# Hybrid block: gated linear attention, S5 state space, gated feed-forward

A Trainium2 kernel in Tile, and a series of changes to it. Each change is traced through the code, then its result is given.

Weights stream in by DMA, are split into high and low F32R parts, and `mm3` forms a projection from three matmuls per tile into PSUM. `do_u` runs the S5 branch: `s5_b` copies a group's columns of `cpc` into `cp`, and `s5_tile` projects into `bu`, rotates, scans and reads out. `do_h` runs the linear attention: `hg_group` builds the decay-weighted score tile `S` level by level over `LEV`, with `f` holding prefix products and `SP` suffix products of the gates over spans of h, and `hg_cross` adds the cross-block and meta-token parts. The gated branches are then mixed and passed through the feed-forward. Tile derives the ordering from the accesses, and tiles of one tag share its slots.

## The inputs

The reference program's inputs, by name, type and shape:

~~~text
x: float32 [1, 256, 2048]
meta_tokens: float32 [16, 2048]
lb_logits: float32 [1, 1024]
norm_mix: float32 [1, 2048]
w_in: float32 [1, 2048, 5120]
hg_norm: float32 [1, 1024]
s5_lambda_re: float32 [1, 64, 64]
s5_lambda_im: float32 [1, 64, 64]
s5_log_step: float32 [1, 64]
s5_b_re: float32 [1, 64, 64, 16]
s5_b_im: float32 [1, 64, 64, 16]
s5_c_re: float32 [1, 64, 16, 64]
s5_c_im: float32 [1, 64, 16, 64]
s5_d: float32 [1, 1024]
w_glu: float32 [1, 1024, 1024]
b_glu: float32 [1, 1024]
s5_norm: float32 [1, 1024]
w_out: float32 [1, 2048, 2048]
norm_ffn: float32 [1, 2048]
w_ffn_gate: float32 [1, 2048, 5632]
w_ffn_up: float32 [1, 2048, 5632]
ffn_conv_w: float32 [1, 3, 5632]
ffn_conv_b: float32 [1, 5632]
w_ffn_down: float32 [1, 5632, 2048]
final_norm: float32 [2048]
~~~

## The kernel

This version passes the check below. Parts that the changes do not touch are left out, as marked.

~~~python
from contextlib import ExitStack
import numpy as np
import concourse.bass as bass
import concourse.tile as tile
from concourse import mybir
from concourse._compat import with_exitstack
F32 = mybir.dt.float32
F32R = mybir.dt.float32r
I32 = mybir.dt.int32
AF = mybir.ActivationFunctionType
ALU = mybir.AluOpType
PSUM = bass.MemoryType.PSUM
SEQ = 256
NM = 16
T = SEQ + NM
D = 2048
KD = D // 128
DH = 1024
NH = 8
NG = 64
NP = NG // 2
S5P = 64
S5H = 16
FF = 5632
KF = FF // 128
T0 = NM - 2
NPH = 4
TH = T // NPH
K0 = T0 // NPH
NK = TH - K0
NQ = T - T0
NS = NPH * NK
QS = NS - NQ
EPS = 1e-6
FLOOR = 1e-6
ORDER = "u0 h0 u1 h1 u2 h2 u3 h3 g0 g1 g2 g3"
U0 = 16
NWARM = 8
NWARM2 = 10
LATE = 1.003
LEV = [1, 2, 4, 8, 16, 32, 64]
MAGIC = 12582912.0
# ... lines 43 to 45 left out
TWO_PI = 6.283185307179586
# ... lines 47 to 49 left out
def constants():
    ident = np.eye(128, dtype=np.float32)
    masks = np.zeros((128, len(LEV), 64), np.float32)
    s = np.arange(128)
    for l, h in enumerate(LEV):
        t = np.array([b * 2 * h + h + j for b in range(128 // (2 * h)) for j in range(h)])
        masks[:, l, :] = (s[:, None] // (2 * h) == t[None, :] // (2 * h)) & (s[:, None] % (2 * h) < h)
    misc = np.zeros((128, 34), np.float32)
    misc[:, 7] = 1.0
    misc[:, 15] = (s // S5H) % 2 == 0
    misc[:, 16] = (s // S5H) % 2 == 1
    misc[:, 17] = (s != NM - 1)
    misc[:, 18:26] = (s[:, None] % 32 == np.arange(NH)) & (s[:, None] < 64)
    misc[:, 26:34] = s[:, None] // S5H == np.arange(8)
    return ident, masks.reshape(128, -1), misc
@with_exitstack
def hymba_kernel(ctx: ExitStack, tc: tile.TileContext, x, meta, lb_logits, norm_mix, w_in, hg_norm,
# ... lines 67 to 69 left out
    nc = tc.nc
    act, dve, pool, pe, sp = nc.scalar, nc.vector, nc.gpsimd, nc.tensor, nc.sync
    def fact(dst, src, func=AF.Identity, **kw):
        act.activation(out=dst, in_=src, func=func, **kw)
    def tt(dst, a, b, op, eng=dve):
        eng.tensor_tensor(out=dst, in0=a, in1=b, op=op)
    def ts(dst, a, s1, op0, s2=None, op1=None, eng=dve):
        if op1 is None:
            eng.tensor_scalar(out=dst, in0=a, scalar1=s1, scalar2=None, op0=op0)
        else:
            eng.tensor_scalar(out=dst, in0=a, scalar1=s1, scalar2=s2, op0=op0, op1=op1)
    def stt(dst, a, s, b, op0, op1, **kw):
        dve.scalar_tensor_tensor(out=dst, in0=a, scalar=s, in1=b, op0=op0, op1=op1, **kw)
    class pri:
        def __init__(self, off):
            self.off = int(off * 100000)
        def __enter__(self):
            tc.cur_priority += self.off
        def __exit__(self, *a):
            tc.cur_priority -= self.off
    MUL, ADD, SUB, MAX, MIN = ALU.mult, ALU.add, ALU.subtract, ALU.max, ALU.min
    const = ctx.enter_context(tc.tile_pool(name="const", bufs=1))
    xnp = ctx.enter_context(tc.tile_pool(name="xn", bufs=1))
    wrp = ctx.enter_context(tc.tile_pool(name="wr", bufs=3))
    wsp = ctx.enter_context(tc.tile_pool(name="ws", bufs=3))
    resp = ctx.enter_context(tc.tile_pool(name="res", bufs=1))
    ident = const.tile([128, 128], F32, name="ident")
    masks = const.tile([128, len(LEV), 64], F32, name="masks")
    misc = const.tile([128, 34], F32, name="misc")
    ones = const.tile([128, 128], F32, name="ones")
    onehot = misc[:, 0:15]
    def rsqrt(p, src, shape, scale, nm, eps=EPS, tags=None):
        tg = tags or (nm + "v", nm + "y", nm + "t")
        v = p.tile(shape, F32, tag=tg[0], name=nm + "v")
        y = p.tile(shape, F32, tag=tg[1], name=nm + "y")
        t = p.tile(shape, F32, tag=tg[2], name=nm + "t")
        ts(v, src, scale, MUL, eps, ADD)
        ts(t.bitcast(I32), v.bitcast(I32), 1, ALU.logical_shift_right)
        ts(y.bitcast(I32), t.bitcast(I32), -1, MUL, 0x5F3759DF, ADD)
        for _ in range(3):
            tt(t, y, y, MUL)
            stt(t, v, -0.5, t, MUL, MUL)
            stt(y, t, 1.5, y, ADD, MUL)
        return y
    def wload(src, parts=1):
        raw = wrp.tile([128, 2, 1024], F32, tag="raw", name="raw")
        if parts == 2:
            for a in range(2):
                sp.dma_start(out=raw[:, a].rearrange("p (a n) -> p a n", n=src.shape[2]), in_=src[:, 4 * a:4 * a + 4])
            return raw
        sp.dma_start(out=raw.rearrange("p a n -> p (a n)").rearrange("p (a n) -> p a n", n=src.shape[2]), in_=src)
        return raw
    early = []
    deps = []
    def wunit(src):
        with pri(-4):
            return wsplit(early.pop(0), (dve, pool), 2, deps.pop(0)) if early else wsplit(wload(src))
    def wsplit(raw, eng=(dve, dve), parts=1, dep=None):
        res = []
        n = 1024 // parts
        for hf in range(2):
            hi = wsp.tile([128, 1024], F32R, tag="whi", name="whi")
            lo = wsp.tile([128, 1024], F32R, tag="wlo", name="wlo")
            if dep is not None and dep[hf] is not None:
                act.copy(out=hi[:, 0:1], in_=dep[hf])
            for i in range(parts):
# ... lines 136 to 140 left out
    def colunit(w, k, c):
        return w[k * 1024:(k + 1) * 1024, c * 256:(c + 1) * 256].rearrange("(a p) n -> p a n", p=128)
    wpri = [1]
    def mm3(accs, units, rhs, n0, n1):
        last = len(units) - 1
        for ui, (u, k0) in enumerate(units):
            for hf, (hi, lo) in enumerate(u):
                for m in range(2):
                    for k in range(4):
# ... lines 150 to 154 left out
                        xh, xl = rhs(kt)
                        with pri(wpri[0]):
                            pe.matmul(accs[m], lh, xh[:, n0:n1], start=first, stop=False)
                            pe.matmul(accs[m], lh, xl[:, n0:n1], start=False, stop=False)
                            pe.matmul(accs[m], ll, xh[:, n0:n1], start=False, stop=end)
    xh = xnp.tile([128, KD, T], F32R, tag="xh", name="xh")
    xl = xnp.tile([128, KD, T], F32R, tag="xl", name="xl")
    vcol = const.tile([128, 100], F32, name="vcol")
    ccol = const.tile([128, 132], F32, name="ccol")
    V_LB, V_HG, V_D, V_BG, V_S5, V_FFN, V_CB = 0, 8, 16, 24, 32, 40, 56
    lbc = const.tile([128, 2, NH], F32, name="lbc")
    pmms = ExitStack()
    pmm = pmms.enter_context(tc.tile_pool(name="pmm", bufs=3, space=PSUM))
    pa = ExitStack()
    pbu = pa.enter_context(tc.tile_pool(name="pbu", bufs=1, space=PSUM))
    py = pa.enter_context(tc.tile_pool(name="py", bufs=1, space=PSUM))
    psc = pa.enter_context(tc.tile_pool(name="psc", bufs=1, space=PSUM))
    ptp = pa.enter_context(tc.tile_pool(name="ptp", bufs=1, space=PSUM))
    s5s_ = ExitStack()
    s5p = s5s_.enter_context(tc.tile_pool(name="s5", bufs=1))
    ogp = s5s_.enter_context(tc.tile_pool(name="og", bufs=1))
    prs = ExitStack()
    prm = prs.enter_context(tc.tile_pool(name="prm", bufs=1))
    xs = ExitStack()
    xin = xs.enter_context(tc.tile_pool(name="xin", bufs=1))
    tc.cur_priority -= 900000
    xt = [xin.tile([128, D], F32, name=f"x{b}") for b in range(2)]
    xm = xin.tile([NM, D], F32, name="xm")
    sca = ogp.tile([128, NH * NQ], F32, tag="gs", name="sca")
    scb = ogp.tile([128, NH * NQ], F32, tag="oT", name="scb")
    nrow = scb[0:KD, 256:384]
    xT = resp.tile([128, KD, T], F32, name="xT")
    hT = xT[:, :, T0:T]
    tc.cur_priority -= 900000
    sp.dma_start(out=ident, in_=c_ident)
    sp.dma_start(out=xm, in_=meta)
    HD = D // 2
    vrow = scb[0:100, 0:128]
    srow = scb[0:96, 128:256]
    lrow = prm.tile([96, 2], F32, name="lrow")
    crow = prm.tile([66, 2, 128], F32, name="crow")
    pool.dma_start(out=srow[0:32], in_=lam_re.rearrange("o (j g) p -> (o j) (g p)", g=2))
    pool.dma_start(out=srow[32:64], in_=lam_im.rearrange("o (j g) p -> (o j) (g p)", g=2))
    pool.dma_start(out=lrow[64:96], in_=log_step.rearrange("o (j g) -> (o j) g", g=2))
    r0 = 0
    for v, n in ((lb_logits, 8), (hg_norm, 8), (d_skip, 8), (b_glu, 8), (s5_norm, 8),
                 (norm_ffn, 16), (conv_b, KF)):
        pool.dma_start(out=vrow[r0:r0 + n, :], in_=v.rearrange("o (r c) -> (o r) c", c=128))
        r0 += n
    for b in range(2):
# ... lines 205 to 210 left out
    sp.dma_start(out=misc, in_=c_misc)
    sp.dma_start(out=masks, in_=c_masks.rearrange("p (l n) -> p l n", n=64))
    early.append(wload(colunit(w_in, 1, U0)))
    junk = xin.tile([128, D], mybir.dt.bfloat16, name="junk")
    junk2 = xin.tile([128, D], mybir.dt.bfloat16, name="junk2")
    epst = const.tile([128, 1], F32, name="epst")
    dve.memset(epst, EPS)
    def sqrt_rs(src, n, nm, p=prm):
        v, r, y, t = (p.tile([128, 1], F32, name=nm + c) for c in "vryt")
        fact(r[:n], src, AF.Sqrt, scale=1.0 / D, bias=epst[:n])
        ts(v[:n], src, 1.0 / D, MUL, EPS, ADD)
        dve.reciprocal(out=y[:n], in_=r[:n])
        stt(t[:n], y[:n], v[:n], y[:n], MUL, MUL)
        stt(y[:n], t[:n], -3.0, y[:n], ADD, MUL)
        return y[:n]
    def row_rs(a, n, parts, nm):
        ss = prm.tile([128, 2 * parts], F32, name=nm + "ss")
        tot = prm.tile([128, 1], F32, name=nm + "st")
        w = D // (2 * parts)
        for i in range(parts):
            c0, c1 = slice(2 * i * w, (2 * i + 1) * w), slice((2 * i + 1) * w, (2 * i + 2) * w)
            fact(junk[:n, c0], a[:, c0], AF.Square, accum_out=ss[:n, 2 * i:2 * i + 1])
            stt(junk2[:n, c1], a[:, c1], 1.0, a[:, c1], MUL, MUL, accum_out=ss[:n, 2 * i + 1:2 * i + 2])
        dve.tensor_reduce(out=tot[:n], in_=ss[:n], axis=mybir.AxisListType.X, op=ADD)
        return sqrt_rs(tot[:n], n, nm)
    warm = prm.tile([1, 1], F32, name="warm")
    dve.memset(warm, 1.0)
    fact(warm, warm, AF.Sqrt)
    wps = pmm.tile([128, 128], F32, tag="mm", name="wps")
    for _ in range(NWARM):
        pe.matmul(wps, ident, ident, start=True, stop=True)
    rbp = [pmm.tile([128, NM + 128], F32, tag="mm", name=f"rbp{b}") for b in range(2)]
    rbs = xin.tile([128, T], F32, name="rbs")
    def spread(r, n, ps):
        pe.matmul(ps, r.to_broadcast([n, 128]), ident[0:n, 0:n], start=True, stop=True)
    rm = row_rs(xm, NM, 1, "rm")
    rb = [None, None]
    for b in range(2):
# ... lines 249 to 258 left out
        for i in range(4):
            pp, tg = ((pbu, "bu"), (py, "y"), (psc, "sc"), (pbu, "bu"))[i]
            xps = pp.tile([128, 4, 128], F32, tag=tg, name="xps")
# ... lines 262 to 268 left out
        if b == 0:
            xps = ptp.tile([128, KD, NM], F32, tag="tp", name="xps")
# ... lines 271 to 273 left out
            gm = prm.tile([128, KD], F32, name="gm")
            gps = ptp.tile([128, KD], F32, tag="tp", name="gps")
# ... lines 276 to 280 left out
    for kt in range(KD):
        xn = xin.tile([128, T], F32, tag="xn", name="xn", bufs=4)
# ... lines 283 to 287 left out
    vps = ptp.tile([128, 100], F32, tag="tp", name="vps")
# ... lines 289 to 292 left out
    def st(nm, p=prm, tag=None):
        return p.tile([128, NP], F32, tag=tag or nm, name=nm)
    dve.tensor_copy(out=srow[64:96].rearrange("p (g q) -> p g q", g=2),
                    in_=lrow[64:96].unsqueeze(2).to_broadcast([32, 2, S5P]))
    sps = ptp.tile([128, 96], F32, tag="tp", name="sps")
# ... lines 298 to 336 left out
    pw = s5p.tile([128, 9, 2, NP], F32, name="pw")
# ... lines 338 to 367 left out
    le = prm.tile([128, NH], F32, name="le")
    lg = vcol[:, V_LB:V_LB + NH]
    tt(lz, lg, lg, SUB)
    lq = prm.tile([128, NH], F32, name="lq")
# ... lines 372 to 379 left out
    pt = st("pt", tag="s1")
    def square(d_, a_):
        stt(pt, pw[:, a_, 1], -2.0, pw[:, a_, 1], MUL, MUL)
        stt(pw[:, d_, 1], pw[:, a_, 0], 2.0, pw[:, a_, 1], MUL, MUL)
        ts(pw[:, d_, 0], pt, 1.0, ADD)
    for a_ in range(6):
        square(a_ + 1, a_)
    p2 = [prm.tile([128, 2, NP], F32, name=f"p2{i}") for i in range(2)]
# ... lines 388 to 392 left out
    a2 = s5p.tile([128, 2, NP], F32, name="a2")
    tt(a2, pw[:, 1], r2.unsqueeze(1).to_broadcast([128, 2, NP]), MUL)
    ew = s5p.tile([128, NP, 3, 17], F32, name="ew")
# ... lines 396 to 400 left out
    cpc = s5p.tile([128, NP, NPH, 2, S5H], F32, name="cpc")
# ... lines 402 to 404 left out
    for hb in range(2):
        for ri in range(2):
            tp = ptp.tile([128, 4, 128], F32, tag="tp", name="ctp")
# ... lines 408 to 424 left out
    fact(ew[:, :, 0, 16:17].rearrange("p j b -> p (j b)"), pw[:, 6, 1], AF.Copy, scale=-1.0)
    def c_kinds(hb):
        hs_ = slice(16 * hb, 16 * hb + 16)
        cv = cpc[:, hs_]
        for d_, s_, n, (ar, ai) in ((0, 3, 1, (zr, zi)), (1, 0, 1, (abr, xi)), (2, 0, 2, (a2[:, 0], a2[:, 1]))):
            t_ = [sca[:, 1024 * i:1024 * i + 512 * n].rearrange("p (j k r h) -> p j k r h", k=n, r=2, h=S5H)
                  for i in range(2)]
            for z, w in zip(t_, (ar, ai)):
                tt(z.rearrange("p j k r h -> p j (k r h)"), cv[:, :, s_:s_ + n].rearrange("p j k r h -> p j (k r h)"),
                   w[:, hs_].unsqueeze(2).to_broadcast([128, 16, 32 * n]), MUL)
            tt(cv[:, :, d_:d_ + n, 0], t_[0][:, :, :, 0], t_[1][:, :, :, 1], ADD)
            tt(cv[:, :, d_:d_ + n, 1], t_[0][:, :, :, 1], t_[1][:, :, :, 0], SUB)
    c_kinds(0)
    cpt = [s5p.tile([128, 4, NPH, 2, 2, S5H], F32, name=f"cp{i}") for i in range(2)]
    r4t = [s5p.tile([128, 2, 4, TH], F32, name=f"r4t{i}") for i in range(1)]
    for z_ in r4t + cpt:
        pool.memset(z_, 0.0)
    cps = ptp.tile([128, 132], F32, tag="tp", name="cps")
# ... lines 443 to 447 left out
    hgp = hgs.enter_context(tc.tile_pool(name="hg", bufs=1))
    s5ws = ExitStack()
    s5w = s5ws.enter_context(tc.tile_pool(name="s5w", bufs=2))
    ysb = s5p.tile([128, 8, NPH, TH], F32, name="ysb")
    def s5_b(j):
        js = slice(4 * j, 4 * j + 4)
        bp = s5w.tile([128, NPH, 2, 4, S5H], F32, tag="bp", name="bp", bufs=1)
        for ri, b in enumerate((b_re, b_im)):
            sp.dma_start(out=bp[:, 3, ri], in_=b[0, j * 8:(j + 1) * 8].rearrange("(j g) p h -> (g p) j h", g=2))
        for n, ar, ai in ((1, abr[:, js], xi[:, js]), (2, a2[:, 0, js], a2[:, 1, js])):
            src, dst = bp[:, 4 - n:4], bp[:, 4 - 2 * n:4 - n]
            t1 = s5w.tile([128, 2, 2, 4, S5H], F32, tag="bt1", name="bt1", bufs=1)
            t2 = s5w.tile([128, 2, 2, 4, S5H], F32, tag="bt2", name="bt2", bufs=1)
            for t, a in ((t1, ar), (t2, ai)):
                tt(t[:, 0:n].rearrange("p s r j h -> p (s r) j h"), src.rearrange("p s r j h -> p (s r) j h"),
                   a.unsqueeze(1).unsqueeze(3).to_broadcast([128, 2 * n, 4, S5H]), MUL, pool)
            f = lambda z, r: z[:, 0:n, r].rearrange("p s j h -> p s (j h)")
            tt(f(dst, 0), f(t1, 0), f(t2, 1), SUB, pool)
            tt(f(dst, 1), f(t1, 1), f(t2, 0), ADD, pool)
        cp = cpt[j % 2]
        for g in range(2):
            pr = slice(64 * g, 64 * g + 64)
            act.copy(out=cp[pr, :, :, :, g, :].rearrange("p j k r h -> p (j k r) h"),
                     in_=cpc[pr, js].rearrange("p j k r h -> p (j k r) h"))
        bt = s5w.tile([128, 4, 128], F32, tag="bt", name="bt", bufs=1)
        bq = s5w.tile([128, 2, 2, 2, S5H, NPH], F32, tag="bq", name="bq", bufs=1)
        for k in range(2):
            act.copy(out=bq[:, k].rearrange("p r i h s -> p (r i) h s"),
                     in_=bp[:, :, :, k:4:2].rearrange("p s r i h -> p (r i) h s"))
        tp = ptp.tile([128, 4, 128], F32, tag="tp", name="btp")
        for k in range(4):
            pe.transpose(tp[:, k], bq[:, k % 2, k // 2].rearrange("p i h s -> p (i h s)"), ident)
        act.copy(out=bt, in_=tp)
        ktp = ptp.tile([128, 3, S5H], F32, tag="tp", name="ktp")
        for ri in range(2):
            for q in range(4):
                pe.matmul(ktp[32 * q:32 * q + 32], cp[:, q, 0, ri].rearrange("p g h -> p (g h)"),
                          bp[:, 1:4, ri, q], start=(ri == 0), stop=(ri == 1), skip_group_check=True)
        kz = s5w.tile([128, 3, 128], F32, tag="kz", name="kz", bufs=1)
        kw = s5w.tile([128, 3, 8, S5H], F32, tag="bq", name="kw", bufs=1)
        tt(kw, ktp.unsqueeze(2).to_broadcast([128, 3, 8, S5H]),
           misc[:, 26:34].unsqueeze(1).unsqueeze(3).to_broadcast([128, 3, 8, S5H]), MUL)
        tp = ptp.tile([128, 3, 128], F32, tag="tp", name="kwp")
        for k in range(3):
            pe.transpose(tp[:, k], kw[:, k].rearrange("p g h -> p (g h)"), ident)
        act.copy(out=kz, in_=tp)
        return bt, kz, cp
    def s5_u(j, ps):
        pv = ps.rearrange("p (k s) -> p s k", s=NPH)
        act.copy(out=ysb[:, j], in_=pv)
    def s5_split(j):
        R = s5w.tile([128, 2, 2, TH], F32, tag="R", name="R")
        for q in range(4):
            h = 64 * (q // 2)
            for g in range(2):
                c = 32 * q + 16 * g
                sp.dma_start(out=R[h:h + 64, q % 2, g], in_=ysb[c:c + 16, j])
        return (R,)
    def s5_rot(j):
        W = s5w.tile([128, 3, 4, TH], F32, tag="W", name="W", bufs=1)
        P = s5w.tile([128, 2, 2, 4 * TH], F32, tag="P", name="P", bufs=1)
        js = slice(4 * j, 4 * j + 4)
        act.copy(out=W[:, :, :, 0:17], in_=ew[:, js].rearrange("p j c b -> p c j b"))
        for lv, n in ((7, 17), (8, 34)):
            c, sn = (pw[:, lv, i, js].unsqueeze(1).unsqueeze(3).to_broadcast([128, 2, 4, n]) for i in range(2))
            tmp, tmq = (P[:, i].rearrange("p b (j n) -> p b j n", j=4) for i in range(2))
            tt(tmp[:, :, :, 0:n], W[:, 0:2, :, 0:n], sn, MUL)
            tt(tmq[:, :, :, 0:n], W[:, 1:3, :, 0:n], c, MUL)
            tt(W[:, 1:3, :, n:2 * n], tmq[:, :, :, 0:n], tmp[:, :, :, 0:n], ADD)
            fact(W[:, 0, :, n:2 * n], W[:, 2, :, n:2 * n], AF.Copy, scale=-1.0)
        act.copy(out=r4t[0][:, :, :, 1:TH],
                 in_=r4[:, js].unsqueeze(1).unsqueeze(3).to_broadcast([128, 2, 4, TH - 1]))
        return W, P
    def s5_tile(j, R, bt, kz, cp):
        W, P = s5_rot(j)
        bu = pbu.tile([128, 2, 512], F32, tag="bu", name="bu")
        def project(ri, p, i, g):
            h, gr = slice(64 * i, 64 * i + 64), slice(64 * g, 64 * g + 64)
            return pe.matmul(bu[gr, i, (2 * ri + p) * TH:(2 * ri + p + 1) * TH], bt[h, 2 * ri + p, gr], R[h, p, g],
                             start=True, stop=True)
        parts = [(ri, p, i, g) for ri in range(2) for p in (1, 0) for i in (1, 0) for g in (1, 0)]
        with tc.issue_after(project(*parts[0]).ins):
            for a_ in parts[1:]:
                project(*a_)
        def rot(k):
            wv = W[:, 0:2, 2 * k:2 * k + 2] if k is not None else W[:, 0:2]
            n = 2 * TH if k is not None else 4 * TH
            return bass.AP(wv.tensor, wv.offset, [list(wv.ap[0]), [4 * TH, 2], [4 * TH, 2], [1, n]])
        for i in range(2):
            tt(P[:, :, :, 2 * i * TH:2 * (i + 1) * TH], rot(i),
               bu[:, i, 0:4 * TH].rearrange("p (r n) -> p r n", r=2).unsqueeze(1).to_broadcast([128, 2, 2, 2 * TH]), MUL)
        m = s5w.tile([128, 2, 4 * TH], F32, tag="m", name="m", bufs=1)
        tt(m, P[:, :, 0], P[:, :, 1], ADD)
        mf = m.rearrange("p r n -> p (r n)")
        dve.tensor_tensor_scan(out=mf, data0=r4t[0].rearrange("p r j k -> p (r j k)"),
                               data1=mf, initial=0.0, op0=MUL, op1=ADD)
        tt(P, rot(None), m.unsqueeze(1).to_broadcast([128, 2, 2, 4 * TH]), MUL)
        xo = s5w.tile([128, 2, 4, TH], F32, tag="xo", name="xo", bufs=1)
        tt(xo.rearrange("p r j k -> p r (j k)"), P[:, :, 0], P[:, :, 1], ADD)
        yps = py.tile([128, NPH, TH], F32, tag="y", name="yps")
        for k in range(3):
            pe.matmul(yps[:, k:3], kz[:, 2 - k], ysb[:, j, 0:3 - k], start=(k == 0), stop=False, skip_group_check=True)
        for p in (3, 0, 1, 2):
            o, c, n0 = (0, 0, 0) if p == 3 else (1, p + 1, 1)
            for ri in range(2):
                for q in range(4):
                    pe.matmul(yps[32 * q:32 * q + 32, p, n0:TH], cp[:, q, c, ri].rearrange("p g h -> p (g h)"),
                              xo[:, ri, q, 0:TH - n0], start=False, stop=(ri == 1), skip_group_check=True)
        stt(ysb[:, j], ysb[:, j], vcol[:, V_D + j:V_D + j + 1], yps, MUL, ADD)
        yv = ysb[:, j, :, K0:TH]
        gq = s5w.tile([128, NPH, NK], F32, tag="gq", name="gq", bufs=1)
        fact(gq, yv, AF.Square, scale=0.044715 ** 0.5)
        stt(gq, gq, 1.0, yv, ADD, MUL)
        fact(gq, gq, AF.Sigmoid, scale=2.0 * (2.0 / np.pi) ** 0.5)
        tt(yv, yv, gq, MUL)
    oT = ogp.tile([128, NH, NQ], F32, tag="oT", name="oT")
    gs = ogp.tile([128, NH, NQ], F32, tag="gs", name="gs")
    kts = [hgp.tile([128, 4, 128], F32, name=f"kt{i}") for i in range(2)]
    for k in kts:
        pool.memset(k, 0.0)
    def hg_f(h0, accs):
        f = hgp.tile([128, 2, T], F32, tag="PP", name="PP")
        k = hgp.tile([128, 2, T], F32, tag="k", name="k")
        for m in range(2):
            h = h0 + m
            fact(k[:, m], accs[m], AF.Sigmoid, scale=-1.0)
            fact(f[:, m], accs[m], AF.Sigmoid)
            fact(f[:, m], f[:, m], AF.Identity, scale=lbc[:, 1, h:h + 1], bias=lbc[:, 0, h:h + 1])
        ts(f, f, FLOOR, MAX)
        return f, k
    def hg_q(h0, accs):
        q = hgp.tile([128, 2, NQ], F32, tag="q", name="q")
        sg = hgp.tile([128, 2, NQ], F32, tag="sg", name="sg")
        for m in range(2):
            fact(sg[:, m], accs[m], AF.Sigmoid)
            stt(q[:, m], accs[m], lbc[:, 1, h0 + m:h0 + m + 1], sg[:, m], MUL, MUL)
        return q
    def hg_i(accs):
        iv = hgp.tile([128, 2, T], F32, tag="iv", name="iv")
        for m in range(2):
            act.copy(out=iv[:, m], in_=accs[m])
        tp = ptp.tile([128, 4, 128], F32, tag="tp", name="vtp")
        for m in range(2):
            for b in range(2):
                pe.transpose(tp[:, m * 2 + b], iv[:, m, NM + b * 128:NM + (b + 1) * 128], ident)
        v = hgp.tile([128, 4, 128], F32, tag="v", name="v")
        act.copy(out=v, in_=tp)
        tp = ptp.tile([128, 4, 128], F32, tag="tp", name="vtp")
        for m in range(2):
            pe.transpose(tp[0:NM, m], iv[:, m, 0:NM], ident)
        vm = hgp.tile([NM, 2, 128], F32, tag="vm", name="vm")
        act.copy(out=vm, in_=tp[0:NM, 0:2])
        return v, vm
    def hg_g(h0, accs):
        sg = hgp.tile([128, 2, NQ], F32, tag="sg", name="sg")
        for m in range(2):
            fact(sg[:, m], accs[m], AF.Sigmoid)
            stt(gs[:, h0 + m], accs[m], vcol[:, V_HG + h0 + m:V_HG + h0 + m + 1], sg[:, m], MUL, MUL)
    def hg_group(h0, f, k, q, v, vm):
        S = hgp.tile([128, 4, 128], F32, tag="S", name="S")
        SP = hgp.tile([128, 2, T], F32, tag="SP", name="SP")
        pool.memset(SP, 1.0)
        ps = psc.tile([128, 4, 128], F32, tag="sc", name="dps")
        for m in range(2):
            for b in range(2):
                pe.matmul(ps[:, m * 2 + b], k[:, m, NM + 128 * b:NM + 128 * (b + 1)],
                          q[:, m, 2 + 128 * b:2 + 128 * (b + 1)], start=True, stop=True)
        tt(S, ps, ident.unsqueeze(1).to_broadcast([128, 4, 128]), MUL)
        q4 = q[:, :, 2:NQ]
        for l, h in enumerate(LEV):
            nb = 256 // (2 * h)
            qh = hgp.tile([128, 2, nb, h], F32, tag="qh", name="qh", bufs=3)
            tt(qh, q4.rearrange("p m (n s t) -> p m n s t", s=2, t=h)[:, :, :, 1],
               f[:, :, NM:T].rearrange("p m (n s t) -> p m n s t", s=2, t=h)[:, :, :, 1], MUL)
            if h == 1:
                lhs = [k[:, m, NM + 128 * b:NM + 128 * (b + 1)] for m in range(2) for b in range(2)]
            else:
                kt = kts[l % 2]
                tt(kt.rearrange("p (m b) t -> p m (b t)", b=2).rearrange("p m (n s t) -> p m n s t", s=2, t=h)[:, :, :, 0],
                   k[:, :, NM:T].rearrange("p m (n s t) -> p m n s t", s=2, t=h)[:, :, :, 0],
                   SP[:, :, NM:T].rearrange("p m (n s t) -> p m n s t", s=2, t=h)[:, :, :, 0], MUL)
                lhs = [kt[:, i] for i in range(4)]
            ps = psc.tile([128, 4, 64], F32, tag="sc", name="lps")
            qf = qh.rearrange("p m n t -> p (m n t)")
            if h >= 32:
                for b0 in range(0, 128, 2 * h):
                    for i in range(4):
                        pe.matmul(ps[b0:b0 + h, i, 0:h], lhs[i][:, b0:b0 + h],
                                  qf[:, 64 * i + b0 // 2:64 * i + b0 // 2 + h], start=True, stop=True)
                    act.copy(out=S[b0:b0 + h, :, b0 + h:b0 + 2 * h], in_=ps[b0:b0 + h, :, 0:h])
            else:
                for i in range(4):
                    pe.matmul(ps[:, i], lhs[i], qf[:, 64 * i:64 * (i + 1)], start=True, stop=True)
                nb1 = 128 // (2 * h)
                mk = masks[:, l].bitcast(I32).rearrange("p (n t) -> p n t", t=h)
                dve.copy_predicated(
                    out=S.rearrange("p b (n s t) -> p b n s t", s=2, t=h)[:, :, :, 1],
                    mask=mk.unsqueeze(1).to_broadcast([128, 4, nb1, h]),
                    data=ps.rearrange("p b (n t) -> p b n t", t=h))
            t0 = 0 if 2 * h <= NM else NM
            fv = f[:, :, t0:T].rearrange("p m (n s t) -> p m n s t", s=2, t=h)
            sv = SP[:, :, t0:T].rearrange("p m (n s t) -> p m n s t", s=2, t=h)
            n = (T - t0) // (2 * h)
            tt(sv[:, :, :, 0], sv[:, :, :, 0], fv[:, :, :, 1, h - 1:h].to_broadcast([128, 2, n, h]), MUL)
            tt(fv[:, :, :, 1], fv[:, :, :, 1], fv[:, :, :, 0, h - 1:h].to_broadcast([128, 2, n, h]), MUL)
        return S, SP
    def hg_cross(h0, f, f15, k, q, v, vm, S, SP):
        kx = hgp.tile([128, 2, 128], F32, tag="qh", name="kx", bufs=3)
        tt(kx, k[:, :, NM:NM + 128], SP[:, :, NM:NM + 128], MUL)
        km = hgp.tile([128, 2, NM], F32, tag="km", name="km")
        tt(km, k[:, :, 0:NM], SP[:, :, 0:NM], MUL)
        qm = hgp.tile([128, 2, NQ], F32, tag="qm", name="qm")
        qx = hgp.tile([128, 2, 128], F32, tag="qh", name="qx", bufs=3)
        tt(qm[:, :, 2:130], q[:, :, 2:130], f[:, :, NM:NM + 128], MUL)
        tt(qx, q[:, :, 130:NQ], f[:, :, NM + 128:T], MUL)
        tt(qm[:, :, 130:NQ], qx, f[:, :, NM + 127:NM + 128].to_broadcast([128, 2, 128]), MUL)
        tt(qm[:, :, 0:1], q[:, :, 0:1], f15, MUL)
        dve.tensor_copy(out=qm[:, :, 1:2], in_=q[:, :, 1:2])
        ps = psc.tile([128, 2, 128], F32, tag="sc", name="xps")
        for m in range(2):
            pe.matmul(ps[:, m], kx[:, m], qx[:, m], start=True, stop=True)
        sx = hgp.tile([128, 2, 128], F32, tag="sx", name="sx")
        act.copy(out=sx, in_=ps)
        sm = hgp.tile([NM, 2, NQ], F32, tag="iv", name="sm")
        for m in range(2):
            ps = psc.tile([128, NQ], F32, tag="sc", name="mps")
            pe.matmul(ps[0:NM], km[:, m], qm[:, m], start=True, stop=True)
            act.copy(out=sm[:, m, 1:NQ], in_=ps[0:NM, 1:NQ])
            ts(sm[:, m, 0:1], ps[0:NM, 0:1], misc[0:NM, 17:18], MUL)
        for m in range(2):
            ps = psc.tile([128, NQ], F32, tag="sc", name="ops")
            pe.matmul(ps, vm[:, m], sm[:, m], start=True, stop=False)
            pe.matmul(ps[:, 2:130], v[:, 2 * m], S[:, 2 * m], start=False, stop=False)
            pe.matmul(ps[:, 130:NQ], v[:, 2 * m], sx[:, m], start=False, stop=False)
            pe.matmul(ps[:, 130:NQ], v[:, 2 * m + 1], S[:, 2 * m + 1], start=False, stop=True)
            act.copy(out=oT[:, h0 + m], in_=ps)
    def chunk(w, c, n0=0):
        units = [(wunit(colunit(w, k, c)), k * 8) for k in range(2)]
        accs = [pmm.tile([128, T - n0], F32, tag="mm", name="acc") for _ in range(2)]
        mm3(accs, units, lambda kt: (xh[:, kt], xl[:, kt]), n0, T)
        return accs
    def do_u(c):
        accs = chunk(w_in, 16 + c)
        with pri(-3):
            for m in range(2):
                s5_u(2 * c + m, accs[m])
        for m in range(2):
            s5_tile(2 * c + m, *s5_split(2 * c + m), *s5_b(2 * c + m))
        if c == 1:
            c_kinds(1)
    def do_h(g):
        accs = chunk(w_in, 4 + g)
        with pri(-3):
            f, k = hg_f(2 * g, accs)
            f15 = hgp.tile([128, 2, 1], F32, tag="f15", name="f15")
            dve.reciprocal(out=f15, in_=f[:, :, NM - 1:NM])
        accs = chunk(w_in, g, T0)
        with pri(-3):
            q = hg_q(2 * g, accs)
        accs = chunk(w_in, 8 + g)
        with pri(-3):
            v, vm = hg_i(accs)
        with pri(-2):
            S, SP = hg_group(2 * g, f, k, q, v, vm)
            hg_cross(2 * g, f, f15, k, q, v, vm, S, SP)
    def do_g(c):
        accs = chunk(w_in, 12 + c, T0)
        with pri(-3):
            hg_g(2 * c, accs)
    for o in ORDER.split():
# ... lines 718 to 720 left out
    tlp = tls.enter_context(tc.tile_pool(name="tl", bufs=1))
    gh = tlp.tile([128, 8, 2 * NS], F32R, name="gh")
    gl = gh[:, :, NS:2 * NS]
    gh = gh[:, :, 0:NS]
    def sp_view(a):
        return a.rearrange("p (s k) -> p s k", s=NPH)
    for j in range(8):
        yv = ysb[:, j, :, K0:TH]
        act.copy(out=sp_view(gh[:, j]), in_=yv)
        tt(sp_view(gl[:, j]), yv, sp_view(gh[:, j]).bitcast(F32), SUB)
    ssum = tlp.tile([128, NS], F32, name="ssum")
    for c in range(4):
        u = [(wunit(colunit(w_glu, 0, c)), 0)]
        accs = [pmm.tile([128, NS], F32, tag="mm", name="acc") for _ in range(2)]
        mm3(accs, u, lambda kt: (gh[:, kt], gl[:, kt]), 0, NS)
        with pri(-3):
            for m in range(2):
                j = 2 * c + m
                sg = tlp.tile([128, NS], F32, tag="sq", name="sgl", bufs=3)
# ... lines 740 to 742 left out
                sq = ssum if j == 0 else tlp.tile([128, NS], F32, tag="sq", name="sq", bufs=3)
# ... lines 744 to 746 left out
    s5s = py.tile([128, NS], F32, tag="y", name="s5s")
    with pri(LATE):
        pe.matmul(s5s, ones, ssum, start=True, stop=True)
    mh = xnp.tile([128, KD, T], F32R, tag="xh", name="mh")
    ml = xnp.tile([128, KD, T], F32R, tag="xl", name="ml")
    with pri(-2):
        hps = psc.tile([8, NQ], F32, tag="sc", name="hps")
        for h in range(NH):
            sq = hgp.tile([128, NQ], F32, tag="qh", name="sq", bufs=3)
# ... lines 756 to 758 left out
        hr2 = hgp.tile([40, NQ], F32R, tag="SP", name="hr2")
# ... lines 760 to 762 left out
        hsel = hgp.tile([40, NH], F32R, tag="f15", name="hsel")
        dve.tensor_copy(out=hsel, in_=misc[0:40, 18:26])
        for h in range(NH):
            tt(oT[:, h], oT[:, h], gs[:, h], MUL)
            bp = psc.tile([128, NQ], F32, tag="sc", name="bps")
# ... lines 768 to 772 left out
    for c in range(8):
        u = [(wunit(colunit(w_out, 0, c)), 0)]
        accs = [pmm.tile([128, NQ], F32, tag="mm", name="acc") for _ in range(2)]
# ... lines 776 to 793 left out
    pf = pfs.enter_context(tc.tile_pool(name="pf", bufs=5, space=PSUM))
    fip = ctx.enter_context(tc.tile_pool(name="fi", bufs=1))
    ffp = ctx.enter_context(tc.tile_pool(name="ff", bufs=1))
    f1s = ExitStack()
    f1p = f1s.enter_context(tc.tile_pool(name="f1", bufs=1))
    hsum = f1p.tile([128, NQ], F32, name="hsum")
    fh = fip.tile([128, KD, NQ], F32R, name="fh")
    fl = fip.tile([128, KD, NQ], F32R, name="fl")
    for c in range(8):
        u = [(wunit(colunit(w_out, 1, c)), 8)]
        accs = [pmm.tile([128, NQ], F32, tag="mm", name="acc") for _ in range(2)]
        mm3(accs, u, mixr, QS, NS)
        for m in range(2):
# ... lines 807 to 813 left out
            else:
                sq = f1p.tile([128, NQ], F32, tag="sq", name="sq", bufs=2)
                fact(sq, hT[:, kt], AF.Square)
                tt(hsum, hsum, sq, ADD)
    hs = pmm.tile([128, NQ], F32, tag="mm", name="hs")
# ... lines 819 to 821 left out
    rsb = const.tile([128, NQ], F32, name="rsb")
    dve.tensor_copy(out=rsb, in_=rh_)
    at = ffp.tile([128, KF, SEQ], F32, name="at")
    fw = f1p
    ffr = lambda kt: (fh[:, kt], fl[:, kt])
    for c in range(FF // 256):
        accs = [pf.tile([128, NQ], F32, tag="f", name="ga") for _ in range(2)]
        mm3(accs, [(wunit(colunit(w_gate, k, c)), k * 8) for k in range(2)], ffr, 0, NQ)
        for m in range(2):
            j = 2 * c + m
            a = fw.tile([128, NQ], F32, tag="a", name="a", bufs=2)
            b = fw.tile([128, SEQ], F32, tag="b", name="b", bufs=2)
# ... lines 834 to 840 left out
        accs = [pf.tile([128, NQ], F32, tag="f", name="ua") for _ in range(2)]
# ... lines 842 to 849 left out
    dp = ctx.enter_context(tc.tile_pool(name="dp", bufs=2))
    pd = ctx.enter_context(tc.tile_pool(name="pd", bufs=1, space=PSUM))
    gfin = dp.tile([128, D], F32, name="gfin", bufs=1)
    sp.dma_start(out=gfin, in_=final_norm.rearrange("(o n) -> o n", o=1).to_broadcast([128, D]))
    ts(gfin, gfin, -0.5, MUL)
    dps = [[pd.tile([128, 512], F32, name=f"d{t}{n}") for n in range(4)] for t in range(2)]
# ... lines 856 to 861 left out
    NT = 3
    thl = [xnp.tile([128, 2, D], F32R, tag=t, name="t" + t) for t in ("xh", "xl")]
    dhl = [dp.tile([128, D], F32R, name=f"dhl{i}", bufs=1) for i in range(2)]
    def act_split(j):
        ah = dp.tile([128, SEQ], F32R, tag="ah", name="ah", bufs=NT)
        al = dp.tile([128, SEQ], F32R, tag="al", name="al", bufs=NT)
        act.copy(out=ah, in_=at[:, j])
        tt(al, at[:, j], ah.bitcast(F32), SUB)
        return ah, al
    def down_mm(a, w, t, n, end):
        tk = slice(t * 128, (t + 1) * 128)
        (ah, al), (hi, lo) = a, w(n)
        pe.matmul(dps[t][n], ah[:, tk], hi, start=False, stop=False, skip_group_check=True)
        pe.matmul(dps[t][n], al[:, tk], hi, start=False, stop=False, skip_group_check=True)
        pe.matmul(dps[t][n], ah[:, tk], lo, start=False, stop=end, skip_group_check=True)
# ... lines 877 to 884 left out
    for i in range(NT):
        j = KF - NT + i
        with pri(-4):
            raw = wrp.tile([128, D], F32, tag="raw", name="raw")
# ... lines 889 to 895 left out
    for t in range(2):
        sacc = dp.tile([128, 4], F32, tag="sacc", name="sacc")
        obs = []
        for n in range(4):
            for i, (a, w) in enumerate(last):
                down_mm(a, w, t, n, i == NT - 1)
            jk = dp.tile([128, 512], mybir.dt.bfloat16, tag="jk", name="jk")
            fact(jk, dps[t][n], AF.Square, accum_out=sacc[:, n:n + 1])
            obs.append(dp.tile([128, 512], F32, tag="ob", name="ob", bufs=5))
            if n < 3:
                tt(obs[n], dps[t][n], gfin[:, n * 512:(n + 1) * 512], MUL)
        stot = dp.tile([128, 1], F32, tag="stot", name="stot")
# ... lines 908 to 921 left out
_INS = ['x', 'meta_tokens', 'lb_logits', 'norm_mix', 'w_in', 'hg_norm', 's5_lambda_re', 's5_lambda_im',
# ... lines 923 to 925 left out
def kernel(**inputs):
# ... lines 927 to 930 left out
    def add(name, a):
        arrays[name] = a
        args.append(nc.dram_tensor(name, a.shape, mybir.dt.from_np(a.dtype), kind="ExternalInput").ap())
# ... lines 934 to 938 left out
    args.append(nc.dram_tensor("out_0", (SEQ, D), F32, kind="ExternalOutput").ap())
# ... lines 940 to 944 left out
~~~

## The check

Each version is built for the chip and then run in the instruction-level simulator with its race detector on. The run must end, and the outputs must be finite and agree with the reference within bounds. A version can fail by a data race (a PSUM bank conflict among them), a semaphore race, a deadlock, NaN or inf, wrong values, a read of memory that it has not written, or a refusal by the build. The simulator fills memory that was never written with NaN and refuses most reads of bytes that still belong to an earlier tile. Tile gives a tile its slot at its first write; tiles of one tag take their slots in the order in which the code first writes them, while other ready work may be reordered; a deadlock over slots is found when the kernel is built.

## Change 1, to the kernel above

~~~diff
--- before.py
+++ after.py
@@ -39,6 +39,7 @@
 NWARM2 = 10
 LATE = 1.003
 LEV = [1, 2, 4, 8, 16, 32, 64]
+MBLK = 4
 MAGIC = 12582912.0
 LOG2E = 1.4426950408889634
 LN2_HI = 0.693359375
@@ -49,11 +50,12 @@
 PI2_C = TWO_PI - PI2_A - PI2_B
 def constants():
     ident = np.eye(128, dtype=np.float32)
-    masks = np.zeros((128, len(LEV), 64), np.float32)
+    masks = np.zeros((128, 5, 64), np.float32)
     s = np.arange(128)
-    for l, h in enumerate(LEV):
+    masks[:, 0:2] = ((s[:, None] // MBLK == s[None, :] // MBLK) & (s[:, None] <= s[None, :])).reshape(128, 2, 64)
+    for l, h in enumerate((4, 8, 16)):
         t = np.array([b * 2 * h + h + j for b in range(128 // (2 * h)) for j in range(h)])
-        masks[:, l, :] = (s[:, None] // (2 * h) == t[None, :] // (2 * h)) & (s[:, None] % (2 * h) < h)
+        masks[:, 2 + l, :] = (s[:, None] // (2 * h) == t[None, :] // (2 * h)) & (s[:, None] % (2 * h) < h)
     misc = np.zeros((128, 34), np.float32)
     misc[:, 7] = 1.0
     misc[:, 15] = (s // S5H) % 2 == 0
@@ -94,7 +96,7 @@
     wsp = ctx.enter_context(tc.tile_pool(name="ws", bufs=3))
     resp = ctx.enter_context(tc.tile_pool(name="res", bufs=1))
     ident = const.tile([128, 128], F32, name="ident")
-    masks = const.tile([128, len(LEV), 64], F32, name="masks")
+    masks = const.tile([128, 5, 64], F32, name="masks")
     misc = const.tile([128, 34], F32, name="misc")
     ones = const.tile([128, 128], F32, name="ones")
     onehot = misc[:, 0:15]
@@ -563,7 +565,8 @@
     oT = ogp.tile([128, NH, NQ], F32, tag="oT", name="oT")
     gs = ogp.tile([128, NH, NQ], F32, tag="gs", name="gs")
     kts = [hgp.tile([128, 4, 128], F32, name=f"kt{i}") for i in range(2)]
-    for k in kts:
+    S = hgp.tile([128, 4, 128], F32, name="S")
+    for k in kts + [S]:
         pool.memset(k, 0.0)
     def hg_f(h0, accs):
         f = hgp.tile([128, 2, T], F32, tag="PP", name="PP")
@@ -604,42 +607,52 @@
             fact(sg[:, m], accs[m], AF.Sigmoid)
             stt(gs[:, h0 + m], accs[m], vcol[:, V_HG + h0 + m:V_HG + h0 + m + 1], sg[:, m], MUL, MUL)
     def hg_group(h0, f, k, q, v, vm):
-        S = hgp.tile([128, 4, 128], F32, tag="S", name="S")
         SP = hgp.tile([128, 2, T], F32, tag="SP", name="SP")
         pool.memset(SP, 1.0)
+        def halves(a, h, t0=NM):
+            return a[:, :, t0 - (T - a.shape[2]):].rearrange("p m (n s t) -> p m n s t", s=2, t=h)
+        def widen(h):
+            t0 = 0 if 2 * h <= NM else NM
+            fv, sv = halves(f, h, t0), halves(SP, h, t0)
+            n = (T - t0) // (2 * h)
+            if h == 1:
+                act.copy(out=sv[:, :, :, 0], in_=fv[:, :, :, 1])
+            else:
+                tt(sv[:, :, :, 0], sv[:, :, :, 0], fv[:, :, :, 1, h - 1:h].to_broadcast([128, 2, n, h]), MUL)
+            tt(fv[:, :, :, 1], fv[:, :, :, 1], fv[:, :, :, 0, h - 1:h].to_broadcast([128, 2, n, h]), MUL)
+        widen(1)
+        widen(2)
+        kt = kts[0]
+        qt, rv = (hgp.tile([128, 2, 256], F32, tag=t_, name=n_) for t_, n_ in (("sg", "qt"), ("qm", "rv")))
+        dve.reciprocal(out=rv, in_=SP[:, :, NM:T])
+        tt(kt.rearrange("p (m b) t -> p m (b t)", b=2), k[:, :, NM:T], SP[:, :, NM:T], MUL)
+        tt(qt, q[:, :, 2:NQ], rv, MUL)
         ps = psc.tile([128, 4, 128], F32, tag="sc", name="dps")
         for m in range(2):
             for b in range(2):
-                pe.matmul(ps[:, m * 2 + b], k[:, m, NM + 128 * b:NM + 128 * (b + 1)],
-                          q[:, m, 2 + 128 * b:2 + 128 * (b + 1)], start=True, stop=True)
-        tt(S, ps, ident.unsqueeze(1).to_broadcast([128, 4, 128]), MUL)
-        q4 = q[:, :, 2:NQ]
-        for l, h in enumerate(LEV):
+                pe.matmul(ps[:, m * 2 + b], kt[:, m * 2 + b], qt[:, m, 128 * b:128 * (b + 1)], start=True, stop=True)
+        dve.copy_predicated(out=S, mask=masks[:, 0:2].bitcast(I32).rearrange("p a t -> p (a t)").unsqueeze(1)
+                            .to_broadcast([128, 4, 128]), data=ps)
+        for l, h in enumerate((4, 8, 16, 32, 64)):
             nb = 256 // (2 * h)
             qh = hgp.tile([128, 2, nb, h], F32, tag="qh", name="qh", bufs=3)
-            tt(qh, q4.rearrange("p m (n s t) -> p m n s t", s=2, t=h)[:, :, :, 1],
-               f[:, :, NM:T].rearrange("p m (n s t) -> p m n s t", s=2, t=h)[:, :, :, 1], MUL)
-            if h == 1:
-                lhs = [k[:, m, NM + 128 * b:NM + 128 * (b + 1)] for m in range(2) for b in range(2)]
-            else:
-                kt = kts[l % 2]
-                tt(kt.rearrange("p (m b) t -> p m (b t)", b=2).rearrange("p m (n s t) -> p m n s t", s=2, t=h)[:, :, :, 0],
-                   k[:, :, NM:T].rearrange("p m (n s t) -> p m n s t", s=2, t=h)[:, :, :, 0],
-                   SP[:, :, NM:T].rearrange("p m (n s t) -> p m n s t", s=2, t=h)[:, :, :, 0], MUL)
-                lhs = [kt[:, i] for i in range(4)]
+            tt(qh, halves(q, h)[:, :, :, 1], halves(f, h)[:, :, :, 1], MUL)
+            kt = kts[(l + 1) % 2]
+            tt(halves(kt.rearrange("p (m b) t -> p m (b t)", b=2), h)[:, :, :, 0],
+               halves(k, h)[:, :, :, 0], halves(SP, h)[:, :, :, 0], MUL)
             ps = psc.tile([128, 4, 64], F32, tag="sc", name="lps")
             qf = qh.rearrange("p m n t -> p (m n t)")
             if h >= 32:
                 for b0 in range(0, 128, 2 * h):
                     for i in range(4):
-                        pe.matmul(ps[b0:b0 + h, i, 0:h], lhs[i][:, b0:b0 + h],
+                        pe.matmul(ps[b0:b0 + h, i, 0:h], kt[:, i, b0:b0 + h],
                                   qf[:, 64 * i + b0 // 2:64 * i + b0 // 2 + h], start=True, stop=True)
                     act.copy(out=S[b0:b0 + h, :, b0 + h:b0 + 2 * h], in_=ps[b0:b0 + h, :, 0:h])
             else:
                 for i in range(4):
-                    pe.matmul(ps[:, i], lhs[i], qf[:, 64 * i:64 * (i + 1)], start=True, stop=True)
+                    pe.matmul(ps[:, i], kt[:, i], qf[:, 64 * i:64 * (i + 1)], start=True, stop=True)
                 nb1 = 128 // (2 * h)
-                mk = masks[:, l].bitcast(I32).rearrange("p (n t) -> p n t", t=h)
+                mk = masks[:, 2 + l].bitcast(I32).rearrange("p (n t) -> p n t", t=h)
                 dve.copy_predicated(
                     out=S.rearrange("p b (n s t) -> p b n s t", s=2, t=h)[:, :, :, 1],
                     mask=mk.unsqueeze(1).to_broadcast([128, 4, nb1, h]),
~~~

The change replaces the diagonal product and the two finest levels of hg_group with one masked product per MBLK block, built from kt and qt, and makes S a single tile zeroed once. Two things are to be checked: whether qt, scaled by the reciprocal of SP, stays finite and gives the right decay under the mask, and whether every element of S is correct for each group that reuses it.

`widen(1)` and `widen(2)` leave `SP[s]` as the product of the gates after s up to the end of its block of 4, three gates or fewer. `ts(f, f, FLOOR, MAX)` keeps each gate at 1e-6 or more, so `SP` is at least 1e-18 and `rv` at most 1e18. `kt` is a sigmoid times `SP`, so at most 1 with gates of at most 1. Against fp32's 3.4e38 this leaves a factor of 1e20 for `q` and the 128-term sum, so `ps` is finite even where the mask is zero. For s <= t in one block, `SP[s]` times `rv[t]` is the gates s+1 to t, and 1 on the diagonal. `masks[:, 0:2]` keeps exactly these pairs.

`pool.memset(k, 0.0)` zeroes `S` once. Each group then writes every pair s <= t of a 128 block: blocks of 4 by mask, h = 4, 8, 16 through `masks[:, 2 + l]` with indices 2 to 4 of 5, and h = 32, 64 by `act.copy`. Pairs with s > t lie in no mask and no copy and stay zero. Tile orders the next group's writes of `S` after the reads in `hg_cross`.

Verdict: it passes the check.

Result: the version passed the check.

## Change 2, on top of change 1

~~~diff
--- before.py
+++ after.py
@@ -39,7 +39,7 @@
 NWARM2 = 10
 LATE = 1.003
 LEV = [1, 2, 4, 8, 16, 32, 64]
-MBLK = 4
+MBLK = 8
 MAGIC = 12582912.0
 LOG2E = 1.4426950408889634
 LN2_HI = 0.693359375
@@ -50,10 +50,10 @@
 PI2_C = TWO_PI - PI2_A - PI2_B
 def constants():
     ident = np.eye(128, dtype=np.float32)
-    masks = np.zeros((128, 5, 64), np.float32)
+    masks = np.zeros((128, 4, 64), np.float32)
     s = np.arange(128)
     masks[:, 0:2] = ((s[:, None] // MBLK == s[None, :] // MBLK) & (s[:, None] <= s[None, :])).reshape(128, 2, 64)
-    for l, h in enumerate((4, 8, 16)):
+    for l, h in enumerate((8, 16)):
         t = np.array([b * 2 * h + h + j for b in range(128 // (2 * h)) for j in range(h)])
         masks[:, 2 + l, :] = (s[:, None] // (2 * h) == t[None, :] // (2 * h)) & (s[:, None] % (2 * h) < h)
     misc = np.zeros((128, 34), np.float32)
@@ -96,7 +96,7 @@
     wsp = ctx.enter_context(tc.tile_pool(name="ws", bufs=3))
     resp = ctx.enter_context(tc.tile_pool(name="res", bufs=1))
     ident = const.tile([128, 128], F32, name="ident")
-    masks = const.tile([128, 5, 64], F32, name="masks")
+    masks = const.tile([128, 4, 64], F32, name="masks")
     misc = const.tile([128, 34], F32, name="misc")
     ones = const.tile([128, 128], F32, name="ones")
     onehot = misc[:, 0:15]
@@ -624,16 +624,23 @@
         widen(2)
         kt = kts[0]
         qt, rv = (hgp.tile([128, 2, 256], F32, tag=t_, name=n_) for t_, n_ in (("sg", "qt"), ("qm", "rv")))
-        dve.reciprocal(out=rv, in_=SP[:, :, NM:T])
-        tt(kt.rearrange("p (m b) t -> p m (b t)", b=2), k[:, :, NM:T], SP[:, :, NM:T], MUL)
-        tt(qt, q[:, :, 2:NQ], rv, MUL)
+        h = MBLK // 2
+        ktv = kt.rearrange("p (m b) t -> p m (b t)", b=2)
+        for sd, a in ((0, SP), (1, f)):
+            av = halves(a, h)[:, :, :, sd]
+            dve.reciprocal(out=halves(rv, h)[:, :, :, sd], in_=av)
+        for sd, a in ((0, SP), (1, f)):
+            av, iv_ = halves(a, h)[:, :, :, sd], halves(rv, h)[:, :, :, sd]
+            tt(halves(qt, h)[:, :, :, sd], halves(q, h)[:, :, :, sd], (iv_, av)[sd], MUL)
+            tt(halves(ktv, h)[:, :, :, sd], halves(k, h)[:, :, :, sd], (av, iv_)[sd], MUL)
         ps = psc.tile([128, 4, 128], F32, tag="sc", name="dps")
         for m in range(2):
             for b in range(2):
                 pe.matmul(ps[:, m * 2 + b], kt[:, m * 2 + b], qt[:, m, 128 * b:128 * (b + 1)], start=True, stop=True)
         dve.copy_predicated(out=S, mask=masks[:, 0:2].bitcast(I32).rearrange("p a t -> p (a t)").unsqueeze(1)
                             .to_broadcast([128, 4, 128]), data=ps)
-        for l, h in enumerate((4, 8, 16, 32, 64)):
+        widen(h)
+        for l, h in enumerate((8, 16, 32, 64)):
             nb = 256 // (2 * h)
             qh = hgp.tile([128, 2, nb, h], F32, tag="qh", name="qh", bufs=3)
             tt(qh, halves(q, h)[:, :, :, 1], halves(f, h)[:, :, :, 1], MUL)
@@ -657,12 +664,7 @@
                     out=S.rearrange("p b (n s t) -> p b n s t", s=2, t=h)[:, :, :, 1],
                     mask=mk.unsqueeze(1).to_broadcast([128, 4, nb1, h]),
                     data=ps.rearrange("p b (n t) -> p b n t", t=h))
-            t0 = 0 if 2 * h <= NM else NM
-            fv = f[:, :, t0:T].rearrange("p m (n s t) -> p m n s t", s=2, t=h)
-            sv = SP[:, :, t0:T].rearrange("p m (n s t) -> p m n s t", s=2, t=h)
-            n = (T - t0) // (2 * h)
-            tt(sv[:, :, :, 0], sv[:, :, :, 0], fv[:, :, :, 1, h - 1:h].to_broadcast([128, 2, n, h]), MUL)
-            tt(fv[:, :, :, 1], fv[:, :, :, 1], fv[:, :, :, 0, h - 1:h].to_broadcast([128, 2, n, h]), MUL)
+            widen(h)
         return S, SP
     def hg_cross(h0, f, f15, k, q, v, vm, S, SP):
         kx = hgp.tile([128, 2, 128], F32, tag="qh", name="kx", bufs=3)
~~~

The change doubles MBLK to 8, scales the two halves of each block by SP and f or their reciprocals, and drops one mask and one level. Two things are to be checked: whether SP and f span exactly half a block when kt and qt are formed, and whether the mask index and the widen(h) calls match the levels that remain.

`widen(1)` and `widen(2)` run before the product, so `SP` and `f` span 4, and `h = MBLK // 2` is 4. First-half columns use `SP`, second-half columns use `f`, and any pair s <= t of a block gets the gates s+1 to t. The spans hold.

The mask tile has 4 entries; `masks[:, 2 + l]` reads 2 and 3 for h = 8 and 16. `widen(h)` after the product runs with h = 4, then each level widens itself. These match too.

What remains is range. A gate can be as small as `FLOOR` = 1e-6. At the last row of a block `f` is four gates, so `kt` = k/f reaches 1e24; at the first column `SP` is three gates, so `qt` = q/SP reaches 1e18. `pe.matmul` pairs every row with every column before any mask, and this pair reaches 1e42. The Trainium skill, "TensorE: Matmul & The Clock Gate", gives FP32 accumulation, which ends at 3.4e38. `ps`, named `dps`, holds infinities. The mask is zero there, so `S` on a chip would be unharmed; the check refuses the value.

Verdict: it produces NaN or inf.

Result: the version produced NaN or inf.

~~~text
NonfiniteError: dps_1391 has 311 nonfinite elements, 0.47454833984375%
~~~

## Change 3, on top of change 1

~~~diff
--- before.py
+++ after.py
@@ -624,9 +624,15 @@
         widen(2)
         kt = kts[0]
         qt, rv = (hgp.tile([128, 2, 256], F32, tag=t_, name=n_) for t_, n_ in (("sg", "qt"), ("qm", "rv")))
-        dve.reciprocal(out=rv, in_=SP[:, :, NM:T])
-        tt(kt.rearrange("p (m b) t -> p m (b t)", b=2), k[:, :, NM:T], SP[:, :, NM:T], MUL)
-        tt(qt, q[:, :, 2:NQ], rv, MUL)
+        h = MBLK // 2
+        ktv = kt.rearrange("p (m b) t -> p m (b t)", b=2)
+        for sd, a in ((0, SP), (1, f)):
+            av = halves(a, h)[:, :, :, sd]
+            dve.reciprocal(out=halves(rv, h)[:, :, :, sd], in_=av)
+        for sd, a in ((0, SP), (1, f)):
+            av, iv_ = halves(a, h)[:, :, :, sd], halves(rv, h)[:, :, :, sd]
+            tt(halves(qt, h)[:, :, :, sd], halves(q, h)[:, :, :, sd], (iv_, av)[sd], MUL)
+            tt(halves(ktv, h)[:, :, :, sd], halves(k, h)[:, :, :, sd], (av, iv_)[sd], MUL)
         ps = psc.tile([128, 4, 128], F32, tag="sc", name="dps")
         for m in range(2):
             for b in range(2):
@@ -657,12 +663,7 @@
                     out=S.rearrange("p b (n s t) -> p b n s t", s=2, t=h)[:, :, :, 1],
                     mask=mk.unsqueeze(1).to_broadcast([128, 4, nb1, h]),
                     data=ps.rearrange("p b (n t) -> p b n t", t=h))
-            t0 = 0 if 2 * h <= NM else NM
-            fv = f[:, :, t0:T].rearrange("p m (n s t) -> p m n s t", s=2, t=h)
-            sv = SP[:, :, t0:T].rearrange("p m (n s t) -> p m n s t", s=2, t=h)
-            n = (T - t0) // (2 * h)
-            tt(sv[:, :, :, 0], sv[:, :, :, 0], fv[:, :, :, 1, h - 1:h].to_broadcast([128, 2, n, h]), MUL)
-            tt(fv[:, :, :, 1], fv[:, :, :, 1], fv[:, :, :, 0, h - 1:h].to_broadcast([128, 2, n, h]), MUL)
+            widen(h)
         return S, SP
     def hg_cross(h0, f, f15, k, q, v, vm, S, SP):
         kx = hgp.tile([128, 2, 128], F32, tag="qh", name="kx", bufs=3)
~~~

The change builds kt and qt separately for each half of an MBLK block, from SP in one half and f in the other, and calls widen(h) at the end of each level. Two things are to be checked: whether the products in SP and f have the span that each half needs when kt and qt are formed, and whether widen(h) equals the lines it replaces.

`h = MBLK // 2` is 2, so each half of a block has two columns. `widen(1)` and `widen(2)` have already run, so `f` and `SP` span 4, a whole block. In the last row `f` is four gates and in the first column `SP` is three. The halves needed spans of 2, at most two gates and one. With gates at `FLOOR` = 1e-6, `kt` = k/f reaches 1e24 and `qt` = q/SP reaches 1e18.

`widen(h)` is the removed code: `halves` starts at `t0` for tiles of T columns, h is 4 or more in the loop, and the two `tt` keep their order. That place holds.

`pe.matmul` forms every pair of a 128 block, so the last row of a block meets a first column at 1e42, past fp32's 3.4e38, and `ps`, named `dps`, becomes infinite. A second fault follows: row 0 with column 2 takes `SP[0]` times `f[2]`, six gates where gates 1 and 2 are due, so `S` would be wrong on a chip as well. The infinity is met first, because the matmul writes `ps` before `copy_predicated` fills `S`.

Verdict: it produces NaN or inf.

Result: the version produced NaN or inf.

~~~text
NonfiniteError: dps_1391 has 1391 nonfinite elements, 2.12249755859375%
~~~

## Change 4, on top of change 1

This one passes the check and is taken as given; a later change starts from it.

~~~diff
--- before.py
+++ after.py
@@ -657,12 +657,7 @@
                     out=S.rearrange("p b (n s t) -> p b n s t", s=2, t=h)[:, :, :, 1],
                     mask=mk.unsqueeze(1).to_broadcast([128, 4, nb1, h]),
                     data=ps.rearrange("p b (n t) -> p b n t", t=h))
-            t0 = 0 if 2 * h <= NM else NM
-            fv = f[:, :, t0:T].rearrange("p m (n s t) -> p m n s t", s=2, t=h)
-            sv = SP[:, :, t0:T].rearrange("p m (n s t) -> p m n s t", s=2, t=h)
-            n = (T - t0) // (2 * h)
-            tt(sv[:, :, :, 0], sv[:, :, :, 0], fv[:, :, :, 1, h - 1:h].to_broadcast([128, 2, n, h]), MUL)
-            tt(fv[:, :, :, 1], fv[:, :, :, 1], fv[:, :, :, 0, h - 1:h].to_broadcast([128, 2, n, h]), MUL)
+            widen(h)
         return S, SP
     def hg_cross(h0, f, f15, k, q, v, vm, S, SP):
         kx = hgp.tile([128, 2, 128], F32, tag="qh", name="kx", bufs=3)
~~~

## Change 5, on top of change 4

~~~diff
--- before.py
+++ after.py
@@ -630,16 +630,23 @@
         ps = psc.tile([128, 4, 128], F32, tag="sc", name="dps")
         for m in range(2):
             for b in range(2):
-                pe.matmul(ps[:, m * 2 + b], kt[:, m * 2 + b], qt[:, m, 128 * b:128 * (b + 1)], start=True, stop=True)
-        dve.copy_predicated(out=S, mask=masks[:, 0:2].bitcast(I32).rearrange("p a t -> p (a t)").unsqueeze(1)
-                            .to_broadcast([128, 4, 128]), data=ps)
-        for l, h in enumerate((4, 8, 16, 32, 64)):
+                pe.matmul(ps[:, m * 2 + b], k[:, m, NM + 128 * b:NM + 128 * (b + 1)],
+                          q[:, m, 2 + 128 * b:2 + 128 * (b + 1)], start=True, stop=True)
+        tt(S, ps, ident.unsqueeze(1).to_broadcast([128, 4, 128]), MUL)
+        q4 = q[:, :, 2:NQ]
+        for l, h in enumerate(LEV):
             nb = 256 // (2 * h)
             qh = hgp.tile([128, 2, nb, h], F32, tag="qh", name="qh", bufs=3)
-            tt(qh, halves(q, h)[:, :, :, 1], halves(f, h)[:, :, :, 1], MUL)
-            kt = kts[(l + 1) % 2]
-            tt(halves(kt.rearrange("p (m b) t -> p m (b t)", b=2), h)[:, :, :, 0],
-               halves(k, h)[:, :, :, 0], halves(SP, h)[:, :, :, 0], MUL)
+            tt(qh, q4.rearrange("p m (n s t) -> p m n s t", s=2, t=h)[:, :, :, 1],
+               f[:, :, NM:T].rearrange("p m (n s t) -> p m n s t", s=2, t=h)[:, :, :, 1], MUL)
+            if h == 1:
+                lhs = [k[:, m, NM + 128 * b:NM + 128 * (b + 1)] for m in range(2) for b in range(2)]
+            else:
+                kt = kts[l % 2]
+                tt(kt.rearrange("p (m b) t -> p m (b t)", b=2).rearrange("p m (n s t) -> p m n s t", s=2, t=h)[:, :, :, 0],
+                   k[:, :, NM:T].rearrange("p m (n s t) -> p m n s t", s=2, t=h)[:, :, :, 0],
+                   SP[:, :, NM:T].rearrange("p m (n s t) -> p m n s t", s=2, t=h)[:, :, :, 0], MUL)
+                lhs = [kt[:, i] for i in range(4)]
             ps = psc.tile([128, 4, 64], F32, tag="sc", name="lps")
             qf = qh.rearrange("p m n t -> p (m n t)")
             if h >= 32:
@@ -650,9 +657,9 @@
                     act.copy(out=S[b0:b0 + h, :, b0 + h:b0 + 2 * h], in_=ps[b0:b0 + h, :, 0:h])
             else:
                 for i in range(4):
-                    pe.matmul(ps[:, i], kt[:, i], qf[:, 64 * i:64 * (i + 1)], start=True, stop=True)
+                    pe.matmul(ps[:, i], lhs[i], qf[:, 64 * i:64 * (i + 1)], start=True, stop=True)
                 nb1 = 128 // (2 * h)
-                mk = masks[:, 2 + l].bitcast(I32).rearrange("p (n t) -> p n t", t=h)
+                mk = masks[:, l].bitcast(I32).rearrange("p (n t) -> p n t", t=h)
                 dve.copy_predicated(
                     out=S.rearrange("p b (n s t) -> p b n s t", s=2, t=h)[:, :, :, 1],
                     mask=mk.unsqueeze(1).to_broadcast([128, 4, nb1, h]),
~~~

The change restores the identity-masked diagonal product and the loop over all of LEV in hg_group, keeping the lines above them and the existing masks table. Two things are to be checked: whether masks[:, l] holds the mask of level h wherever copy_predicated reads it, and whether f and SP hold products over spans of h on entry to each level.

`masks` still has 5 entries: 0 and 1 are the two column halves of the block mask for MBLK = 4, and 2 to 4 belong to h = 4, 8, 16. The loop over `LEV` reads `masks[:, l]`. At l = 2, 3, 4 the level is 4, 8, 16 and the entry fits. At l = 0 the level is 1, where column 1 stands for t = 3 and needs row 2; entry 0 has rows 0 and 1 there. So `S[2, 3]` keeps the zero that the product with `ident` left, and `S[0, 3]` and `S[1, 3]` take products with the wrong decay. At h = 2, entry 1 marks rows 64 to 127 for columns that begin at t = 2.

`widen(1)` and `widen(2)` stand before the loop, so `f` and `SP` enter level 1 with spans of 4. Writing a for the gates, `qh` at t = 1 uses a0 a1 where a1 is due. Then `widen(1)` runs again, copies a0 a1 into `SP[0]`, and makes `f[1]` a0 a0 a1. Later levels and `hg_cross` inherit these products. The repeated factors are gates of at most 1, so values stay finite: the output is wrong, from the masks at the two finest levels and the decays at every level.

Verdict: it gives wrong values.

Result: the version gave wrong values.

~~~text
output 0 (1, 256, 2048): relative error 6.475e-01 (under 2e-2 is asked for); farthest at (0, 127, 722): -569.2078857421875 for 416.9123229980469
~~~

## Change 6, to the kernel above

~~~diff
--- before.py
+++ after.py
@@ -521,14 +521,14 @@
     def s5_tile(j, R, bt, kz, cp):
         W, P = s5_rot(j)
         bu = pbu.tile([128, 2, 512], F32, tag="bu", name="bu")
-        def project(ri, p, i, g):
-            h, gr = slice(64 * i, 64 * i + 64), slice(64 * g, 64 * g + 64)
-            return pe.matmul(bu[gr, i, (2 * ri + p) * TH:(2 * ri + p + 1) * TH], bt[h, 2 * ri + p, gr], R[h, p, g],
-                             start=True, stop=True)
-        parts = [(ri, p, i, g) for ri in range(2) for p in (1, 0) for i in (1, 0) for g in (1, 0)]
-        with tc.issue_after(project(*parts[0]).ins):
-            for a_ in parts[1:]:
-                project(*a_)
+        for ri in range(2):
+            for p in range(2):
+                for i in range(2):
+                    h = slice(64 * i, 64 * i + 64)
+                    for g in range(2):
+                        gr = slice(64 * g, 64 * g + 64)
+                        pe.matmul(bu[gr, i, (2 * ri + p) * TH:(2 * ri + p + 1) * TH], bt[h, 2 * ri + p, gr], R[h, p, g],
+                                  start=True, stop=True)
         def rot(k):
             wv = W[:, 0:2, 2 * k:2 * k + 2] if k is not None else W[:, 0:2]
             n = 2 * TH if k is not None else 4 * TH
@@ -693,8 +693,6 @@
                 s5_u(2 * c + m, accs[m])
         for m in range(2):
             s5_tile(2 * c + m, *s5_split(2 * c + m), *s5_b(2 * c + m))
-        if c == 1:
-            c_kinds(1)
     def do_h(g):
         accs = chunk(w_in, 4 + g)
         with pri(-3):
~~~

The change issues the bu projection matmuls of s5_tile from plain nested loops without tc.issue_after, and removes the c_kinds(1) call from do_u. Two things are to be checked: whether every element of cpc that s5_b copies into cp has been written for all j, and whether the bu matmuls give the same result in the new order, each with start=True.

`c_kinds(hb)` works on `hs_ = slice(16 * hb, 16 * hb + 16)` of `cpc` and makes kinds 0, 1 and 2 there and remakes kind 3: kind 0 out of kind 3, kind 1 out of kind 0, kinds 2 and 3 out of kinds 0 and 1 with `a2`. `c_kinds(0)` covers indices 0 to 15; the removed `c_kinds(1)` covered 16 to 31. `s5_b(j)` copies `cpc[pr, js]` with all `NPH` = 4 kinds, where `js` is `slice(4 * j, 4 * j + 4)`. For j = 0 to 3 that ends at 15. `ORDER` reaches u2, whose first tile is j = 4, with indices 16 to 19, and there the call that made kinds 0 to 2 is gone.

Each `bu` matmul writes its own place: partitions by `g`, bank by `i`, columns by `2 * ri + p`, up to 4 * 68 = 272 of 512. The Trainium skill, "PSUM — Partial Sum Buffer", states that a first matmul clears status bits, not data, and overwrites its outputs. Nothing accumulates across these 16 matmuls, so their order does not matter.

The `act.copy` from `cpc` into `cp` at j = 4 therefore reads bytes that were never written.

Verdict: it reads memory that it has not written, or goes out of bounds.

Result: the version read memory that it had not written, or went out of bounds.

~~~text
RuntimeError: Attempt to read data for sbuf tensor cpc_512 (id: 106) accessed memory that's partially uninitialized
~~~
